# A change to a kernel

A Trainium2 kernel in raw Bass. Each change is traced through the code before it is run; then its result is given, and at the end why.

## The inputs

From the reference program:

~~~python
D_MODEL = 1024
BATCH = 1
SEQ = 1024
DEPTH = 1
DEC_BATCH = 8
DEC_SEQ = 1
PAST_LEN = 8192
PAGE_SIZE = 128
LRU_W = D_MODEL
LRU_HEADS = 16
LRU_BLOCK = LRU_W // LRU_HEADS
LRU_C = 8.0
CONV_W = 4
SSD_INNER = D_MODEL
SSD_HEADS = 16
SSD_HEAD_DIM = SSD_INNER // SSD_HEADS
SSD_GROUPS = 2
SSD_STATE = 128
SSD_CHUNK = 128
SSD_CONV_DIM = SSD_INNER + 2 * SSD_GROUPS * SSD_STATE
MIX_W = LRU_W + SSD_INNER
IN_COLS = 2 * LRU_W + SSD_INNER + SSD_CONV_DIM + SSD_HEADS
SPLITS = (LRU_W, 2 * LRU_W, 2 * LRU_W + SSD_INNER, 2 * LRU_W + SSD_INNER + SSD_CONV_DIM)
N_EXPERT_GROUPS = 4
EXPERTS_PER_GROUP = 8
N_EXPERTS = N_EXPERT_GROUPS * EXPERTS_PER_GROUP
TOP_K = 2
D_FF_EXPERT = D_MODEL // 2
MOE_BLOCK = 128
N_MOD = 6
LN_EPS = 1e-5
RMS_EPS = 1e-6
kernel_name = 'hymba_rglru_ssd_hmoe_step'
~~~

The reference program's inputs, by name, type and shape:

~~~text
x_prompt: float32 [1, 1024, 1024]
x_sample: float32 [8, 1, 1024]
c_prompt: float32 [1, 1024]
c_sample: float32 [8, 1024]
state_lru_conv: float32 [1, 8, 3, 1024]
state_lru_h: float32 [1, 8, 1024]
state_ssd_conv: float32 [1, 8, 3, 1536]
state_ssd: float32 [1, 8, 16, 64, 128]
w_ada: float32 [1, 1024, 6144]
b_ada: float32 [1, 6144]
w_in: float32 [1, 1024, 4624]
lru_conv_w: float32 [1, 4, 1024]
lru_conv_b: float32 [1, 1024]
lru_wa: float32 [1, 16, 64, 64]
lru_ba: float32 [1, 16, 64]
lru_wx: float32 [1, 16, 64, 64]
lru_bx: float32 [1, 16, 64]
lru_lambda: float32 [1, 1024]
lru_norm_g: float32 [1, 1024]
ssd_conv_w: float32 [1, 4, 1536]
ssd_conv_b: float32 [1, 1536]
ssd_dt_bias: float32 [1, 16]
ssd_a_log: float32 [1, 16]
ssd_d: float32 [1, 16]
ssd_norm_g: float32 [1, 1024]
w_out: float32 [1, 2048, 1024]
ln1_g: float32 [1, 1024]
ln1_b: float32 [1, 1024]
w_rg: float32 [1, 1024, 4]
b_rg: float32 [1, 4]
w_re: float32 [1, 1024, 32]
b_re: float32 [1, 32]
w_gate: float32 [1, 32, 1024, 512]
w_up: float32 [1, 32, 1024, 512]
w_down: float32 [1, 32, 512, 1024]
ln2_g: float32 [1, 1024]
ln2_b: float32 [1, 1024]
~~~

## The kernel

This version passes the check below. Parts that the changes do not touch are left out, as marked.

~~~python
from contextlib import ExitStack
import numpy as np
import concourse.bass as bass
from concourse import mybir
F32 = mybir.dt.float32
F32R = mybir.dt.float32r
I32 = mybir.dt.int32
U32 = mybir.dt.uint32
ALU = mybir.AluOpType
ACT = mybir.ActivationFunctionType
AX = mybir.AxisListType
P = 128
D = 1024
KT = D // P
SEQ = 1024
NT = SEQ // P
DEC = 8
CONV = 4
HEADS = 16
HD = 64
# ... lines 21 to 23 left out
COL_G, COL_Z, COL_XBC = D, 2 * D, 3 * D
# ... lines 25 to 32 left out
TE = SEQ + DEC * CONV
CH = TE // 3
S0 = SEQ + CONV - 1
# ... lines 36 to 39 left out
class Chain:
    def __init__(self, eng, sem, base=0):
        self.eng, self.sem, self.base, self.n = eng, sem, base, 0
    def __call__(self, ins):
        self.n += 1
        ins.then_inc(self.sem, 1)
        self.eng.wait_ge(self.sem, self.base + self.n)
def build_step(nc, x_prompt, x_sample, c_prompt, c_sample, state_lru_conv, state_lru_h, state_ssd_conv,
# ... lines 48 to 53 left out
    def sb(name, shape, dt=F32, scope=None):
        return (scope or ctx).enter_context(nc.sbuf_tensor(name, shape, dt))
    def dram(name, shape, dt=F32):
        return nc.dram_tensor(name, shape, dt, kind="Internal").ap()
    with ctx:
# ... lines 59 to 62 left out
        x_d = dram("x_d", [KT, P, TE])
        z_d = dram("z_d", [KT, P, TE])
        y_d = dram("y_d", [2 * KT, P, SEQ])
        acs_d = dram("acs_d", [NT, HEADS * P])
# ... lines 67 to 70 left out
        ident = sb("ident", [P, P])
        ones = sb("ones", [P, P])
        tri = sb("tri", [P, P])
        PT1 = sb("PT1", [P, KT, 42])
        yS = sb("yS", [P, 2 * KT, DEC])
        exd = sb("exd", [P, KT, 2 * DEC])
        Dch = sb("Dch", [P, KT])
# ... lines 78 to 86 left out
        PS = ctx.enter_context(nc.psum_tensor("PS", [P, 8, 512], F32))
        WORDS, SPLIT = 47640, 23936
        first = ExitStack()
        arena = sb("arena", [P, SPLIT], scope=first)
        def at(off, *dims, parts=P, base=None):
            n = int(np.prod(dims))
            a = base
            if base is None:
                a, off = (arena, off) if off < SPLIT else (upper, off - SPLIT)
            assert off + n <= a.shape[1], (off, dims)
            v = a[0:parts, off:off + n]
            if len(dims) == 2:
                v = v.rearrange("p (a b) -> p a b", a=dims[0])
            if len(dims) == 3:
# ... lines 101 to 107 stand in the diff
        ssT = sb("ssT", [P, 2, KT, 9], scope=first)
        spl = sb("spl", [P, KT, 2], scope=first)
        dtr = sb("dtr", [P, 8, NT + 1, HEADS], scope=first)
        DT, DTA, ACS, TOT, CD, DXW = [dtr[:, i, :, :] for i in range(6)]
# ... lines 112 to 118 stand in the diff
        upper_scope = ExitStack()
        upper = sb("upper", [P, WORDS - SPLIT], scope=upper_scope)
        uT = at(0, KT, TE)
        BC = at(8448, 4, TE)
        wsl = [at(12672 + 1024 * b, KT, P) for b in range(2)]
        A0 = 14720
# ... lines 125 to 127 left out
        xt.append(at(22912, D, parts=DEC))
# ... lines 129 to 131 left out
        cT = at(47128, KT, 32)
        modS = [at(o, 512) for o in (A0, 46300, 23176)]
        xb2 = [at(A0 + 1060 * b, 1060) for b in range(2)]
# ... lines 135 to 154 stand in the diff
        ho = at(A0 + 15232, D, parts=9)
        So = at(A0 + 16256, KT, P)
        acsT = at(47000, P)
        EX = at(45184, KT, P, parts=HEADS)
        itmp = at(46240, NBLK).bitcast(I32)
        dtT = [at(o, 512, parts=HEADS) for o in (23176, 47128)]
# ... lines 161 to 163 left out
        wss = [sb(f"wss{b}", [P, 2, KT, P], F32R, scope=first) for b in range(2)]
        wdts = sb("wdts", [P, 2, KT, HEADS], F32R, scope=first)
        in_first = []
        def sem(name):
            s = nc.alloc_semaphore(name)
            in_first.append(s)
            return s
        pool_gate = sem("pool_gate")
# ... lines 172 to 182 left out
        mod_stored = sem("mod_stored")
# ... lines 184 to 196 left out
        vl = sem("vector_loop_step")
        al = sem("scalar_loop_step")
        w_loaded = [sem(f"w_loaded{b}") for b in range(2)]
        uh_ready = sem("uh_ready")
        ul_ready = sem("ul_ready")
        wh_ready = [sem(f"wh_ready{b}") for b in range(2)]
        wl_ready = [sem(f"wl_ready{b}") for b in range(2)]
        proj_mm = [sem(f"proj_mm{b}") for b in range(2)]
# ... lines 205 to 208 left out
        xo_ready = [sem(f"xo_ready{b}") for b in range(2)]
        xo_stored = [sem(f"xo_stored{b}") for b in range(2)]
        cur_ready = [sem(f"cur_ready{b}") for b in range(2)]
        out_stored = sem("out_stored")
        ys_copied = sem("ys_copied")
        bcr_stored = sem("bcr_stored")
        acs_stored = sem("acs_stored")
        i_mm = sem("i_mm")
        bd_loaded = sem("bd_loaded")
        seg_ready = sem("seg_ready")
        er_ready = sem("er_ready")
        r_loaded = sem("r_loaded")
        xt_mm = sem("xt_mm")
        xd_ready = sem("xd_ready")
# ... lines 223 to 231 stand in the diff
        xw_ready = sem("xw_ready")
        st_mm = sem("st_mm")
        state_ready = sem("state_ready")
        y_mm = sem("y_mm")
        xl_copied = sem("xl_copied")
        lhist_set = sem("lhist_set")
        xlc_ready = sem("xlc_ready")
        gl_ready = sem("gl_ready")
        r_mm = sem("r_mm")
        thr_ready = sem("thr_ready")
        thi_ready = sem("thi_ready")
        la_ready = sem("la_ready")
        lt_ready = sem("lt_ready")
        la2_ready = sem("la2_ready")
        ls_ready = sem("ls_ready")
        yl_ready = sem("yl_ready")
# ... lines 248 to 259 stand in the diff
        gpsimd_once = sem("gpsimd_once")
        (IDENT_MADE, TRI_MADE, EX_MADE, _, UZ, XB2_ZEROED, XB_ZEROED, BD_ZEROED) = \
            (1, 2, 3, 6, 7, 9, 11, 13)
        win_t = w_in[0].rearrange("(k p) n -> p k n", p=P)
        wada_t = w_ada[0].rearrange("(k p) n -> p k n", p=P)
        with nc.Block() as block:
            @block.sync
            def _(sp):
                sp.dma_start(cin[0:1, :], c_prompt).then_inc(c_loaded, 16)
                sp.dma_start(cin[1:9, :], c_sample).then_inc(c_loaded, 16)
                def load_w(col, b):
                    sp.dma_start(wsl[b], win_t[:, :, bass.ds(col, P)]).then_inc(w_loaded[b], 16)
# ... lines 272 to 287 left out
                for t in range(KT):
                    sp.wait_ge(wl_ready[t % 2], t // 2 + 1)
# ... lines 290 to 294 left out
                for b in range(2):
                    sp.wait_ge(wl_ready[b], 5)
                    load_w(COL_XBC + (10 + b) * P, b)
                for r in (1, 2):
                    sp.wait_ge(mod_ready, r)
                    for g in range(4):
                        chunk = 4 * r + g
                        sp.dma_start(mod_d[:, chunk * 512:(chunk + 1) * 512], modS[r][32 * g:32 * g + 9, :])\
                            .then_inc(mod_stored, 16)
                with sp.Fori(0, 4) as i:
# ... lines 305 to 333 stand in the diff
                sp.dma_start(sample_lru_conv[0].rearrange("b k n -> (b k) n"), co[3:27, 0:D]).then_inc(out_stored, 16)
                sp.dma_start(prompt_ssd_conv[0, 0], co[0:3, D:D + XBC]).then_inc(out_stored, 16)
                sp.dma_start(sample_ssd_conv[0].rearrange("b k n -> (b k) n"), co[3:27, D:D + XBC])\
# ... lines 337 to 343 left out
                sp.wait_ge(mod_stored, 16 * 8)
            @block.gpsimd
            def _(gp):
# ... lines 347 to 375 left out
                gp.memset(uT[:, :, SEQ:TE], 0.0).then_inc(gpsimd_once, 1)
                gp.wait_ge(tensor_once, SS_MM)
                for b in range(2):
                    gp.memset(xb2[b][:, 0:3], 0.0).then_inc(gpsimd_once, 1)
                with gp.Fori(0, 4) as i:
                    for b in range(2):
                        gp.wait_ge(xo_ready[b], i + 1)
                        gp.dma_start(x_d[bass.ds(i * 2 + b, 1), :, :].rearrange("a p t -> (a p) t"),
                                     xo[b]).then_inc(xo_stored[b], 16)
                        gp.wait_ge(xo_stored[b], i * 16 + 16)
                        gp.sem_inc(pool_gate, 1)
                with gp.Fori(0, 4) as i:
                    for b in range(2):
                        gp.wait_ge(xo_ready[b], i + 7)
                        gp.dma_start(z_d[bass.ds(i * 2 + b, 1), :, :].rearrange("a p t -> (a p) t"),
                                     xo[b]).then_inc(xo_stored[b], 16)
# ... lines 392 to 437 stand in the diff
            def copy3(b):
                return PS[:, b:b + 3, 0:CH]
            @block.scalar
            def _(act):
                step = Chain(act, ac)
                for dst, src in ((prow[0:4, :], lru_conv_w[0]), (prow[4:5, :], lru_conv_b),
# ... lines 444 to 448 left out
                    act.dma_start(dst, src).then_inc(rows_loaded, 16)
                for dst, src in ((prow2[0:4, :], ssd_conv_w[0]), (prow2[4:5, :], ssd_conv_b),
                                 (prow2[5:29, :], state_ssd_conv[0].rearrange("b k n -> (b k) n"))):
                    act.dma_start(dst, src).then_inc(rows2_loaded, 16)
# ... lines 453 to 469 left out
                for t in range(NT + 1):
                    rows = P if t < NT else DEC
                    act.wait_ge(var_ready, t + 1)
                    act.activation(lnst[0:rows, t % 2, 14:15], lnst[0:rows, t % 2, 13:14], ACT.Sqrt,
                                   bias=eps[0:rows, :]).then_inc(std_ready, 1)
# ... lines 475 to 477 left out
                def conv_tile(b, r, t):
                    act.wait_ge(proj_mm[b], r + 1)
                    act.wait_ge(gpsimd_once, XB2_ZEROED)
                    act.wait_ge(conv_done[b], r)
                    act.activation(xb2[b][:, 3:3 + TE].rearrange("p (a t) -> p a t", a=3), copy3(3 * b),
                                   ACT.Copy).then_inc(px_copied[b], 1)
                    act.wait_ge(px_copied[b], r + 1)
                    rows = xb2[b][:, SEQ + 3:SEQ + 3 + 4 * DEC].rearrange("p (r k) -> p r k", k=4)
                    act.wait_ge(cur_ready[b], r + 1)
                    act.activation(rows[:, :, 0:3], cur2[b][:, 5:29].rearrange("p (r k) -> p r k", k=3),
                                   ACT.Copy).then_inc(hist_set[b], 1)
                    act.wait_ge(hist_set[b], r + 1)
                    act.activation(cso[:, bass.ds(t + KT, 1), 0:3].rearrange("p a k -> p (a k)"),
                                   xb2[b][:, SEQ:SEQ + 3], ACT.Copy).then_inc(al, 1)
                    act.activation(cso[:, bass.ds(t + KT, 1), 3:27].rearrange("p a (r k) -> p (a r) k", k=3),
                                   rows[:, :, 1:4], ACT.Copy).then_inc(al, 1)
                    act.wait_ge(al, t * 2 + 2)
# ... lines 495 to 504 stand in the diff
                    act.wait_ge(u_ready, k + 1)
                    act.wait_ge(vector_once, SAMPLE_READY)
                    act.activation(us[:, 0, k, :], uT[:, k, :], ACT.Copy).then_inc(uh_ready, 1)
                act.wait_ge(small_loaded, 64)
                act.activation(wdts[:, 0, :, :], wdt[:, :, :], ACT.Copy).then_inc(uh_ready, 1)
                def z_tile(b, i):
                    act.wait_ge(proj_mm[b], i + 7)
                    act.wait_ge(xo_ready[b], i + 6)
                    act.activation(cth[b].rearrange("p (a t) -> p a t", a=3), copy3(3 * b), ACT.Tanh,
                                   scale=0.5).then_inc(cth_ready[b], 1)
# ... lines 515 to 518 left out
                act.wait_ge(tensor_once, DTP_MM)
                act.wait_ge(mod_stored, 128)
                for a in range(2):
                    act.activation(dtT[a], PS[0:HEADS, 6 + a, :], ACT.Copy).then_inc(scalar_once, 1)
# ... lines 523 to 525 left out
                act.activation(dtr[:, 6, :, :], dtr[:, 7, :, :], ACT.Exp, scale=-1.0).then_inc(scalar_once, 1)
                act.activation(dtb[:, 1, :], dtb[:, 1, :], ACT.Exp).then_inc(scalar_once, 1)
                w_high(1, 7)
                z_tile(1, 0)
                with act.Fori(1, 3) as i:
                    for b in range(2):
                        w_high(b, i + 7)
                        z_tile(b, i)
                act.wait_ge(vector_once, DXE_IN)
                act.activation(DXW[:, 0:NT, :], DXW[:, 0:NT, :], ACT.Exp).then_inc(scalar_once, 1)
                act.activation(CD[:, 0:NT, :], TOT[:, 0:NT, :], ACT.Exp).then_inc(scalar_once, 1)
# ... lines 537 to 582 stand in the diff
                for a in range(5):
                    step(act.activation(co[:, 512 * a:512 * a + 512], PS[0:27, a, :], ACT.Copy))
                act.wait_ge(tensor_once, HO_MM)
                act.activation(ho.rearrange("p (a n) -> p a n", a=2), PS[0:9, 5:7, :], ACT.Copy).then_inc(scalar_once, 1)
                act.sem_inc(scalar_once, 1)
                act.wait_ge(tensor_once, SO_MM)
                act.activation(So, PS[:, 0:2, :].rearrange("p a (k n) -> p (a k) n", n=P), ACT.Copy).then_inc(scalar_once, 1)
            @block.tensor
            def _(pe):
                pe.wait_ge(gpsimd_once, IDENT_MADE)
# ... lines 593 to 636 left out
                for k in range(KT):
                    mm = pe.transpose(PS[:, 5, 8 * k:8 * k + 8], xt[NT][:, k * P:(k + 1) * P], ident[0:DEC, 0:DEC])
                mm.then_inc(xnT_mm, 1)
                for k in range(4, KT):
                    ada_first(k)
                pe.wait_ge(vector_once, MOD0_READY)
# ... lines 643 to 660 stand in the diff
                        for i, j in PARTS:
                            for a in range(3):
                                mm = pe.matmul(PS[:, 3 * b + a, 0:CH], wss[b][:, i, k, :], us[:, j, k, a * CH:(a + 1) * CH],
                                               start=(k == 0 and (i, j) == PARTS[0]),
                                               stop=(k == KT - 1 and (i, j) == PARTS[-1]))
                    mm.then_inc(proj_mm[b], 1)
# ... lines 667 to 703 left out
                pe.wait_ge(xo_ready[1], 6)
                project_split(1, 6)
                with pe.Fori(1, 3) as i:
                    for b in range(2):
                        pe.wait_ge(xo_ready[b], i + 6)
                        project_split(b, i + 6)
                pe.wait_ge(vector_once, DTA_READY)
                pe.wait_ge(gpsimd_once, TRI_MADE)
                pe.matmul(PS[:, 7, 0:P], tri[:, :], DTA[:, 0:NT, :], start=True, stop=True)
                pe.matmul(PS[:, 7, P:2 * P], ones[:, :], DTA[:, 0:NT, :], start=True, stop=True).then_inc(tensor_once, 1)
                pe.wait_ge(vector_once, ACS_COPIED)
                pe.transpose(PS[:, 7, 2 * P:3 * P], ACS[:, 0:NT, :].rearrange("p c h -> p (c h)"), ident[:, :])\
                    .then_inc(tensor_once, 1)
# ... lines 717 to 770 stand in the diff
                        mm = pe.matmul(PS[:, 3 + a, 0:CH], BDx, xlc[:, a * CH:(a + 1) * CH], start=True, stop=True)
                    mm.then_inc(i_mm, 1)
                pe.wait_ge(ysc_ready, NT)
                pe.wait_ge(thi_ready, NT)
                pe.wait_ge(scalar_once, DXE_READY)
                pe.transpose(PS[0:HEADS, 7, 0:DEC], DT[0:DEC, NT, :], ident[0:DEC, 0:DEC])
                pe.transpose(PS[0:HEADS, 7, DEC:2 * DEC], CD[0:DEC, NT, :], ident[0:DEC, 0:DEC]).then_inc(tensor_once, 1)
# ... lines 778 to 780 left out
                pe.wait_ge(al, 2 * (NT + XT))
# ... lines 782 to 784 left out
                pe.wait_ge(vector_once, DC_READY)
# ... lines 786 to 788 left out
                pe.wait_ge(ys_copied, NT)
                pe.wait_ge(vector_once, BCR_READY)
                for k in range(KT):
                    mm = pe.transpose(PS[0:9, 5 + k // 4, P * (k % 4):P * (k % 4) + P], hso[:, k, :], ident[:, :])
# ... lines 793 to 799 stand in the diff
                step = Chain(ve, vc)
                def log1p_exp_minus(out, x, z, s, s2, q):
                    step(ve.tensor_scalar(s, z, 2.0, None, ALU.add))
# ... lines 803 to 838 left out
                def x_norm(t, rows):
# ... lines 840 to 843 left out
                    ve.tensor_scalar(xt[t], xt[t], lnst[q, d, 12:13], lnst[q, d, 15:16], ALU.subtract, ALU.mult)\
                        .then_inc(xn_ready, 1)
                x_stats(0, P)
                for t in range(1, NT):
                    x_stats(t, P)
                    x_norm(t - 1, P)
# ... lines 850 to 858 stand in the diff
                for b in range(2):
                    w_low(b, 0)
                ve.wait_ge(ada_mm, 1)
                ve.wait_ge(xnT_mm, NT + 1)
                ve.tensor_tensor(modS[0], PS[:, 7, :], bada4[:, 0, :], ALU.add).then_inc(vector_once, 1)
                ve.wait_ge(tensor_once, SS_MM)
# ... lines 865 to 867 left out
                ve.wait_ge(gpsimd_once, UZ)
# ... lines 869 to 886 left out
                def conv(out, row, cur, st, done):
                    st(ve.tensor_scalar(out, row[:, 0:TE], cur[:, 0:1], cur[:, 4:5], ALU.mult, ALU.add))
                    for k in (1, 2):
                        st(ve.scalar_tensor_tensor(out=out, in0=row[:, k:k + TE], scalar=cur[:, k:k + 1], in1=out,
                                                   op0=ALU.mult, op1=ALU.add))
                    ve.scalar_tensor_tensor(out=out, in0=row[:, 3:3 + TE], scalar=cur[:, 3:4], in1=out,
                                            op0=ALU.mult, op1=ALU.add).then_inc(done, 1)
# ... lines 894 to 930 left out
                raw, az, s1, s2, q1 = dtr[:, 2, :, :], dtr[:, 7, :, :], dtr[:, 3, :, :], dtr[:, 4, :, :], dtr[:, 5, :, :]
# ... lines 932 to 947 left out
                ve.wait_ge(tensor_once, ACS_MM)
# ... lines 949 to 952 left out
                ve.wait_ge(vector_once, ACS_COPIED)
                ve.tensor_tensor(DXW[:, 0:NT, :], TOT[:, 0:NT, :], ACS[:, 0:NT, :], ALU.subtract).then_inc(vector_once, 1)
                ve.wait_ge(tensor_once, ACST_MM)
                ve.tensor_copy(acsT, PS[:, 7, 2 * P:3 * P]).then_inc(vector_once, 1)
                ve.wait_ge(tensor_once, DCH_MM)
                step(ve.tensor_copy(Dch[:, :], PS[:, 7, 384:384 + KT]))
                ve.wait_ge(scalar_once, DXE_READY)
# ... lines 960 to 1016 stand in the diff
                    ve.scalar_tensor_tensor(out=lt, in0=la2, scalar=1.0, in1=lt, op0=ALU.add, op1=ALU.mult)\
                        .then_inc(ls_ready, 1)
                    ve.wait_ge(thi_ready, j + 1)
                    st(ve.scalar_tensor_tensor(out=thi, in0=thi, scalar=1.0, in1=xlc, op0=ALU.add, op1=ALU.mult))
# ... lines 1021 to 1037 stand in the diff
                ve.wait_ge(tensor_once, BCR_MM)
                ve.tensor_copy(bcr, PS[0:DEC, 6, :]).then_inc(vector_once, 1)
                ve.wait_ge(tensor_once, EX_MM)
                ve.tensor_copy(exd[:, :, :], PS[:, 7, 64:192].rearrange("p (k c) -> p k c", k=KT)).then_inc(vector_once, 1)
# ... lines 1042 to 1106 left out
        def sem(name):
            return ctx.enter_context(nc.semaphore("late_" + name))
        pool_gate = sem("pool_gate")
# ... lines 1110 to 1186 left out
        vector_once = sem("vector_once")
        (RSEL_READY, A_READY, RANK_READY, _, APART_READY, CTL_READY, IDX_READY, IDXS_READY) = \
# ... lines 1189 to 1192 left out
        gpsimd_once = sem("gpsimd_once")
        ROWIDX_MADE, YS_READY, AM_READY, XG_ZEROED, PLACES_READY = 1, 2, 4, 5, 6
        with nc.Block() as block:
            @block.sync
            def _(sp):
# ... lines 1198 to 1294 left out
            def _(gp):
# ... lines 1296 to 1298 left out
                s_in = state_ssd[0].rearrange("b (k h) p n -> k (h p) b n", h=2)
                s_out = sample_ssd[0].rearrange("b (k h) p n -> k (h p) b n", h=2)
# ... lines 1301 to 1382 left out
            def _(act):
# ... lines 1384 to 1498 left out
            def _(pe):
# ... lines 1500 to 1644 left out
            def _(ve):
# ... lines 1646 to 1749 left out
                n_e, nov, bend, bstart, onesE, _ = [cnt[:, i, :] for i in range(6)]
# ... lines 1751 to 1865 left out
                def combine(t, rows):
                    q, s, d = slice(0, rows), t % RING, t % 2
                    part = f12[s][0][q, :]
# ... lines 1869 to 1928 left out
~~~

## The check

Each version is built for the chip and then run in the instruction-level simulator with its race detector on. The run must end, and the outputs must be finite and agree with the reference within bounds. A version can fail by a data race, a semaphore race, a deadlock, NaN or inf, wrong values, a read of memory that it has not written, or a refusal by the build. The simulator fills memory that was never written with NaN and refuses most reads of bytes that still belong to an earlier tile. The race detector takes semaphore waits and drains, with what follows from them, as order. Queue order serves between TensorE's matmuls and transposes, except in the row-tile case below; on another engine it does not order a compute instruction's write after an earlier compute instruction's read, whatever the distance. It also counts as data races, when nothing orders them, two engines on one PSUM bank and 32-partition quadrant, reads included; two matmuls from different row tiles of one tiling mode into one bank and quadrant; and two Pool instructions in which different Q7 cores both read or both write the same 16 partitions, the cores being counted from each operand's start partition. A wait on an engine's compute instruction covers its earlier compute instructions. Most reads of SBUF or PSUM bytes last written under another tensor's name are refused, padding included.

## Change 1, to the kernel above

~~~diff
--- before.py
+++ after.py
@@ -101,7 +101,6 @@
                 v = v.rearrange("p (a b c) -> p a b c", a=dims[0], b=dims[1])
             return v
         PT2 = sb("PT2", [P, XT, 29], scope=first)
-        cur1 = sb("cur1", [P, 42], scope=first)
         cur2 = [sb(f"cur2{b}", [P, 29], scope=first) for b in range(2)]
         cso = sb("cso", [P, KT + XT, 27], scope=first)
         hso = sb("hso", [P, KT, 9], scope=first)
@@ -112,7 +111,6 @@
         wdt = sb("wdt", [P, KT, HEADS], scope=first)
         dtb = sb("dtb", [P, 2, HEADS], scope=first)
         Dh = sb("Dh", [HEADS, 1], scope=first)
-        acur = sb("acur", [P, HEADS], scope=first)
         bada4 = sb("bada4", [P, 3, 512], scope=first)
         lnst = sb("lnst", [P, 2, 16], scope=first)
         sm = sb("sm", [P, 8, 24], scope=first)
@@ -135,20 +133,17 @@
         cacc = [at(16840 + TE * b, TE) for b in range(2)]
         cth = [at(18952 + TE * b, TE) for b in range(2)]
         xo = [at(21064 + TE * b, TE) for b in range(2)]
-        (Rb, SEG, ER) = [at(A0 + 2048 * i, HEADS, P) for i in range(3)]
-        o = A0 + 6144
-        xst, zst, xdt, xw, Sst, Sin, stmp, xD = [at(o + 1024 * i, KT, P) for i in range(8)]
-        o += 8192
-        bst = at(o, 2, P)
-        CBm = at(o + 256, NT, 2, P)
-        Btok = at(o + 2304, NT, 2, P)
-        o += 4352
-        xbl = at(o, 1060)
-        xlc, gl, thr, thi, la, lt, la2, yl = [at(o + 1060 + TE * i, TE) for i in range(8)]
-        o += 1060 + 8 * TE
-        BDa, BDx = at(o, P), at(o + P, P)
-        o += 256
-        ysC = at(o, KT, P)
+        xlc, gl, thr, thi, la, lt, yl = [at(TE * i, TE) for i in range(7)]
+        la2 = yl
+        xst = at(7 * TE, KT, P)
+        SEG, ER = [at(A0 + 2048 * i, HEADS, P) for i in range(2)]
+        zst, ysC, xw, xdt = [at(18816 + 1024 * i, KT, P) for i in range(4)]
+        S = [at(12672 + 1024 * i, KT, P) for i in range(2)]
+        BDa, BDx = [at(46300 + P * i, P) for i in range(2)]
+        CBm = at(46556, 2, P)
+        Btok = at(47128, 2, P)
+        xbl = bada4[:, :, :].rearrange("p a n -> p (a n)")[:, 0:1060]
+        wraw = [at(40832 + 2048 * b + 1024, KT, P) for b in range(2)]
         dcT = at(A0 + 12032, 2 * DEC, parts=HEADS)
         bcr = at(A0 + 12160, 4 * P, parts=DEC)
         co = at(A0 + 12672, (KT + XT) * P, parts=27)
@@ -223,9 +218,10 @@
         xst_loaded = sem("xst_loaded")
         ysc_ready = sem("ysc_ready")
         zst_loaded = sem("zst_loaded")
-        bst_ready = sem("bst_ready")
+        cb_mm = sem("cb_mm")
+        cbm_ready = sem("cbm_ready")
+        btok_ready = sem("btok_ready")
         ec_ready = sem("ec_ready")
-        sin_ready = sem("sin_ready")
         stmp_ready = sem("stmp_ready")
         segx_ready = sem("segx_ready")
         m_ready = sem("m_ready")
@@ -248,12 +244,12 @@
         yl_stored = sem("yl_stored")
         ysc_stored = sem("ysc_stored")
         tensor_once = sem("tensor_once")
-        (PT1_MM, PT2_MM, CT_MM, SS_MM, DTP_MM, DCH_MM, DT_MM, ACS_MM, ACST_MM, CB_MM, BT_MM, DC_MM, BCR_MM,
-         CO_MM, EX_MM, HO_MM, SO_MM) = range(1, 18)
+        (PT1_MM, PT2_MM, CT_MM, SS_MM, DTP_MM, DCH_MM, DT_MM, ACS_MM, ACST_MM, DC_MM, BCR_MM,
+         CO_MM, EX_MM, HO_MM, SO_MM) = range(1, 16)
         vector_once = sem("vector_once")
         (CS_READY, PT_READY, CT_READY, LAM_READY, MOD0_READY, SS_READY, SAMPLE_READY, DTE_IN, DTA_READY,
-         ACS_COPIED, DXE_IN, ACST_READY, CB_READY, BT_READY, DC_READY, BCR_READY, _) = \
-            (1, 3, 4, 5, 6, 7, 8, 9, 10, 12, 13, 14, 15, 16, 17, 18, 19)
+         ACS_COPIED, DXE_IN, ACST_READY, DC_READY, BCR_READY, _) = \
+            (1, 3, 4, 5, 6, 7, 8, 9, 10, 12, 13, 14, 15, 16, 17)
         scalar_once = sem("scalar_once")
         (CSIG_READY, LAMEXP, DTT_READY, DT_EXP, DXE_READY, HO_READY, CO_READY, SO_READY) = \
             (1, 2, 4, 6, 9, 10, 11, 12)
@@ -305,29 +301,29 @@
                     for b in range(2):
                         sp.wait_ge(wl_ready[b], i + 6)
                         load_w(i * (2 * P) + (COL_Z + b * P), b)
-                with sp.Fori(0, NT) as j:
+                for j in range(NT):
                     for b in range(2):
                         sp.wait_ge(proj_mm[b], j + 10)
-                        load_w(j * P + b * COL_G, b)
+                        col = j * P + b * COL_G
+                        sp.dma_start(wraw[b], win_t[:, :, col:col + P]).then_inc(w_loaded[b], 16)
                     sp.wait_ge(acs_stored, 16)
+                    if j > 0:
+                        sp.wait_ge(y_mm, j)
+                    sp.dma_start(SEG, acs_d[j:j + 1, :].to_broadcast([P, HEADS * P])
+                                 .rearrange("p (h l) -> p h l", h=HEADS)).then_inc(r_loaded, 16)
                     for b in range(2):
                         sp.wait_ge(xo_stored[b], 16 * 8)
-                    sp.wait_ge(xt_mm, j)
-                    sp.wait_ge(xd_ready, j)
-                    sp.dma_start(xst, x_d[:, :, bass.ds(j * P, P)].rearrange("k p t -> p k t")).then_inc(xst_loaded, 16)
-                    sp.wait_ge(seg_ready, j)
-                    sp.wait_ge(er_ready, j)
-                    sp.dma_start(Rb, acs_d[bass.ds(j, 1), :].to_broadcast([P, HEADS * P])
-                                 .rearrange("p (h l) -> p h l", h=HEADS)).then_inc(r_loaded, 16)
+                    if j > 0:
+                        sp.wait_ge(ysc_ready, j)
+                    sp.dma_start(xst, x_d[:, :, j * P:(j + 1) * P].rearrange("k p t -> p k t")).then_inc(xst_loaded, 16)
+                    sp.dma_start(zst, z_d[:, :, j * P:(j + 1) * P].rearrange("k p t -> p k t")).then_inc(zst_loaded, 16)
                     sp.wait_ge(gpsimd_once, BD_ZEROED)
-                    sp.wait_ge(i_mm, j)
+                    if j > 0:
+                        sp.wait_ge(i_mm, j)
                     for wsrc, wdst in ((lru_wa, BDa), (lru_wx, BDx)):
                         for h in range(2):
-                            sp.dma_start(wdst[HD * h:HD * (h + 1), HD * h:HD * (h + 1)],
-                                         wsrc[0, bass.ds(j * 2 + h, 1), :, :].rearrange("a i j -> (a i) j"))\
+                            sp.dma_start(wdst[HD * h:HD * (h + 1), HD * h:HD * (h + 1)], wsrc[0, 2 * j + h, :, :])\
                                 .then_inc(bd_loaded, 16)
-                    sp.wait_ge(ysc_ready, j)
-                    sp.dma_start(zst, z_d[:, :, bass.ds(j * P, P)].rearrange("k p t -> p k t")).then_inc(zst_loaded, 16)
                 sp.wait_ge(bcr_stored, 16)
                 sp.wait_ge(scalar_once, CO_READY)
                 sp.dma_start(prompt_lru_conv[0, 0], co[0:3, 0:D]).then_inc(out_stored, 16)
@@ -392,46 +388,40 @@
                         gp.wait_ge(xo_stored[b], i * 16 + 80)
                 gp.wait_ge(vector_once, ACST_READY)
                 gp.dma_start(acs_d.rearrange("c (h l) -> (c h) l", h=HEADS), acsT).then_inc(acs_stored, 16)
-                gp.wait_ge(vector_once, BT_READY)
-                gp.wait_ge(xo_stored[0], 16 * 8)
-                gp.wait_ge(xo_stored[1], 16 * 8)
+                gp.wait_ge(mod_stored, 128)
                 gp.memset(xbl[:, 0:3], 0.0).then_inc(gpsimd_once, 1)
-                gp.memset(Sst, 0.0).then_inc(gpsimd_once, 1)
+                gp.wait_ge(wl_ready[0], 10)
+                gp.memset(S[0], 0.0).then_inc(gpsimd_once, 1)
                 gp.memset(BDa, 0.0).then_inc(gpsimd_once, 1)
                 gp.memset(BDx, 0.0).then_inc(gpsimd_once, 1)
                 gp.wait_ge(gpsimd_once, XB_ZEROED)
-                with gp.Fori(0, NT) as j:
-                    gp.wait_ge(st_mm, j)
-                    gp.sem_inc(pool_gate, 1)
-                    gp.tensor_copy(bst, Btok[:, bass.ds(j, 1), :, :].rearrange("p a g n -> p (a g) n"))\
-                        .then_inc(bst_ready, 1)
-                    gp.wait_ge(state_ready, j)
-                    gp.wait_ge(y_mm, j)
-                    gp.sem_inc(pool_gate, 1)
-                    gp.tensor_copy(Sin, Sst).then_inc(sin_ready, 1)
-                    gp.tensor_tensor(stmp.rearrange("p k (h q) -> p (k h) q", h=2),
-                                     Sst.rearrange("p k (h q) -> p (k h) q", h=2),
-                                     CD[:, bass.ds(j, 1), :].rearrange("p a h -> p (a h)").unsqueeze(2)
-                                     .to_broadcast([P, HEADS, HD]), ALU.mult).then_inc(stmp_ready, 1)
-                    gp.wait_ge(xst_loaded, j * 16 + 16)
-                    gp.wait_ge(ysc_ready, j)
-                    gp.tensor_tensor(xD, xst, Dch[:, :].unsqueeze(2).to_broadcast([P, KT, P]), ALU.mult)\
-                        .then_inc(xd_ready, 1)
+                gp.wait_ge(wl_ready[1], 10)
+                for j in range(NT):
+                    s_in, s_out = S[j % 2], S[(j + 1) % 2]
+                    if j > 0:
+                        gp.wait_ge(state_ready, j)
+                        gp.wait_ge(y_mm, j)
+                        gp.sem_inc(pool_gate, 1)
+                    gp.tensor_tensor(s_out.rearrange("p k (h q) -> p (k h) q", h=2),
+                                     s_in.rearrange("p k (h q) -> p (k h) q", h=2),
+                                     CD[:, j, :].unsqueeze(2).to_broadcast([P, HEADS, HD]), ALU.mult)\
+                        .then_inc(stmp_ready, 1)
                     gp.wait_ge(er_ready, j + 1)
                     for g in range(2):
                         hs = slice(8 * g, 8 * g + 8)
                         gp.tensor_tensor(ER[:, hs, :], ER[:, hs, :],
-                                         BC[:, 2 + g:3 + g, bass.ds(j * P, P)].to_broadcast([P, 8, P]),
+                                         BC[:, 2 + g:3 + g, j * P:(j + 1) * P].to_broadcast([P, 8, P]),
                                          ALU.mult).then_inc(ec_ready, 1)
+                    gp.wait_ge(xt_mm, j + 1)
+                    gp.tensor_tensor(xst, xst, Dch[:, :].unsqueeze(2).to_broadcast([P, KT, P]), ALU.mult)\
+                        .then_inc(xd_ready, 1)
                     gp.wait_ge(ysc_ready, j + 1)
-                    gp.dma_start(y_d[KT:2 * KT, :, bass.ds(j * P, P)].rearrange("k p t -> p k t"), ysC)\
+                    gp.dma_start(y_d[KT:2 * KT, :, j * P:(j + 1) * P].rearrange("k p t -> p k t"), ysC)\
                         .then_inc(ysc_stored, 16)
                     gp.wait_ge(yl_ready, j + 1)
-                    gp.dma_start(y_d[bass.ds(j, 1), :, :].rearrange("a p t -> (a p) t"), yl[:, 0:SEQ])\
-                        .then_inc(yl_stored, 16)
-                    gp.wait_ge(ysc_stored, j * 16 + 16)
-                    gp.wait_ge(yl_stored, j * 16 + 16)
-                    gp.sem_inc(pool_gate, 1)
+                    gp.dma_start(y_d[j], yl[:, 0:SEQ]).then_inc(yl_stored, 16)
+                gp.wait_ge(ysc_stored, NT * 16)
+                gp.wait_ge(yl_stored, NT * 16)
                 gp.wait_ge(vector_once, BCR_READY)
                 gp.dma_start(bcs_d.rearrange("i (b n) -> b i n", b=DEC), bcr.rearrange("p (i n) -> p i n", i=4))\
                     .then_inc(bcr_stored, 16)
@@ -495,10 +485,10 @@
                     act.wait_ge(conv_done[b], r + 1)
                     act.wait_ge(xo_ready[b], r)
                     act.activation(cth[b], cacc[b], ACT.Tanh).then_inc(cth_ready[b], 1)
-                def w_high(b, r):
+                def w_high(b, r, raw=None):
                     act.wait_ge(w_loaded[b], r * 16 + 16)
                     act.wait_ge(proj_mm[b], r)
-                    act.activation(wss[b][:, 0, :, :], wsl[b], ACT.Copy).then_inc(wh_ready[b], 1)
+                    act.activation(wss[b][:, 0, :, :], wsl[b] if raw is None else raw, ACT.Copy).then_inc(wh_ready[b], 1)
                 for b in range(2):
                     w_high(b, 0)
                 for k in range(KT):
@@ -537,46 +527,56 @@
                 act.activation(CD[:, NT, :], DTA[:, NT, :], ACT.Exp).then_inc(scalar_once, 1)
                 for b in range(2):
                     z_tile(b, 3)
-                act.wait_ge(vector_once, BT_READY)
-                act.wait_ge(xo_stored[0], 16 * 8)
-                act.wait_ge(xo_stored[1], 16 * 8)
-                with act.Fori(0, NT) as j:
+                    w_high(b, 10, wraw[b])
+                for j in range(NT):
                     act.wait_ge(r_loaded, j * 16 + 16)
-                    act.wait_ge(y_mm, j)
-                    act.activation(ER, Rb, ACT.Exp).then_inc(er_ready, 1)
-                    act.wait_ge(seg_ready, j + 1)
-                    act.activation(SEG, SEG, ACT.Exp).then_inc(segx_ready, 1)
+                    if j > 0:
+                        act.wait_ge(y_mm, j)
+                    act.activation(ER, SEG, ACT.Exp).then_inc(er_ready, 1)
+                    act.wait_ge(cb_mm, j + 1)
+                    if j > 0:
+                        act.wait_ge(st_mm, j)
+                    act.activation(Btok, PS[:, 7, 0:2 * P].rearrange("p (g n) -> p g n", g=2), ACT.Copy)\
+                        .then_inc(btok_ready, 1)
                     act.wait_ge(proj_mm[0], j + 11)
-                    act.wait_ge(xlc_ready, j)
+                    if j > 0:
+                        act.wait_ge(xlc_ready, j)
                     act.wait_ge(gpsimd_once, XB_ZEROED)
                     act.activation(xbl[:, 3:3 + TE].rearrange("p (a t) -> p a t", a=3), copy3(0),
                                    ACT.Copy).then_inc(xl_copied, 1)
                     act.wait_ge(xl_copied, j + 1)
                     rows = xbl[:, SEQ + 3:SEQ + 3 + 4 * DEC].rearrange("p (r k) -> p r k", k=4)
-                    act.wait_ge(cur_ready[0], j + 7)
-                    act.activation(rows[:, :, 0:3], cur1[:, 18:42].rearrange("p (r k) -> p r k", k=3),
+                    act.activation(rows[:, :, 0:3], PT1[:, j, 18:42].rearrange("p (r k) -> p r k", k=3),
                                    ACT.Copy).then_inc(lhist_set, 1)
                     act.wait_ge(lhist_set, j + 1)
-                    act.activation(cso[:, bass.ds(j, 1), 0:3].rearrange("p a k -> p (a k)"),
-                                   xbl[:, SEQ:SEQ + 3], ACT.Copy).then_inc(al, 1)
-                    act.activation(cso[:, bass.ds(j, 1), 3:27].rearrange("p a (r k) -> p (a r) k", k=3),
-                                   rows[:, :, 1:4], ACT.Copy).then_inc(al, 1)
+                    act.activation(cso[:, j, 0:3], xbl[:, SEQ:SEQ + 3], ACT.Copy).then_inc(al, 1)
+                    act.activation(cso[:, j, 3:27].rearrange("p (r k) -> p r k", k=3), rows[:, :, 1:4], ACT.Copy)\
+                        .then_inc(al, 1)
+                    act.wait_ge(seg_ready, j + 1)
+                    act.activation(SEG, SEG, ACT.Exp).then_inc(segx_ready, 1)
+                    if j + 1 < NT:
+                        w_high(0, 11 + j, wraw[0])
                     act.wait_ge(proj_mm[1], j + 11)
-                    act.wait_ge(yl_ready, j)
+                    if j > 0:
+                        act.wait_ge(yl_ready, j)
                     act.activation(gl.rearrange("p (a t) -> p a t", a=3), copy3(3), ACT.Gelu_apprx_tanh)\
                         .then_inc(gl_ready, 1)
                     act.wait_ge(r_mm, j + 1)
                     act.activation(thr.rearrange("p (a t) -> p a t", a=3), copy3(0), ACT.Tanh, scale=0.5,
-                                   bias=cur1[:, 5:6]).then_inc(thr_ready, 1)
+                                   bias=PT1[:, j, 5:6]).then_inc(thr_ready, 1)
                     act.wait_ge(thr_ready, j + 1)
-                    act.wait_ge(yl_ready, j)
-                    act.activation(lt, thr, ACT.Tanh, scale=cur1[:, 7:8], bias=cur1[:, 7:8]).then_inc(lt_ready, 1)
-                    act.activation(la, thr, ACT.Exp, scale=cur1[:, 8:9], bias=cur1[:, 8:9]).then_inc(la_ready, 1)
+                    act.activation(lt, thr, ACT.Tanh, scale=spl[:, j, 0:1], bias=spl[:, j, 0:1]).then_inc(lt_ready, 1)
+                    act.activation(la, thr, ACT.Exp, scale=spl[:, j, 1:2], bias=spl[:, j, 1:2]).then_inc(la_ready, 1)
                     act.wait_ge(la_ready, j + 1)
+                    if j > 0:
+                        act.wait_ge(yl_stored, j * 16)
+                        act.wait_ge(ys_copied, j)
                     act.activation(la2, la, ACT.Square).then_inc(la2_ready, 1)
                     act.wait_ge(i_mm, j + 1)
                     act.activation(thi.rearrange("p (a t) -> p a t", a=3), copy3(3), ACT.Tanh, scale=0.5,
-                                   bias=cur1[:, 6:7]).then_inc(thi_ready, 1)
+                                   bias=PT1[:, j, 6:7]).then_inc(thi_ready, 1)
+                    if j + 1 < NT:
+                        w_high(1, 11 + j, wraw[1])
                     act.wait_ge(ls_ready, j * 2 + 1)
                     act.activation(lt, lt, ACT.Sqrt, scale=0.25).then_inc(ls_ready, 1)
                 act.wait_ge(tensor_once, CO_MM)
@@ -643,18 +643,13 @@
                 for c in range(4):
                     mm = pe.transpose(PS[:, 6, P * c:P * (c + 1)], modS[0][:, P * c:P * (c + 1)], ident[:, :])
                 mm.then_inc(tensor_once, 1)
-                def project(b, w_round):
-                    pe.wait_ge(w_loaded[b], w_round * 16 + 16)
-                    for k in range(KT):
-                        for a in range(3):
-                            mm = pe.matmul(PS[:, 3 * b + a, 0:CH], wsl[b][:, k, :], uT[:, k, a * CH:(a + 1) * CH],
-                                           start=(k == 0), stop=(k == KT - 1))
-                    mm.then_inc(proj_mm[b], 1)
                 PARTS = ((0, 0), (0, 1), (1, 0))
-                def project_split(b, w_round, by_slice=False):
+                def project_split(b, w_round, by_slice=False, half_way=None):
                     pe.wait_ge(wh_ready[b], w_round + 1)
                     pe.wait_ge(wl_ready[b], w_round + 1)
                     for k in range(KT):
+                        if half_way is not None and k == KT // 2:
+                            chunk_products(half_way)
                         if by_slice:
                             pe.wait_ge(uh_ready, k + 1)
                             pe.wait_ge(ul_ready, k + 1)
@@ -717,54 +712,50 @@
                 for b in range(2):
                     pe.wait_ge(xo_ready[b], 9)
                     project_split(b, 9)
+                def chunk_products(j):
+                    part = slice(j * P, (j + 1) * P)
+                    if j > 0:
+                        pe.wait_ge(ysc_ready, j)
+                    for g in range(2):
+                        pe.matmul(PS[:, 6, P * g:P * g + P], BC[:, g, part], BC[:, 2 + g, part], start=True, stop=True)
+                    for g in range(2):
+                        mm = pe.transpose(PS[:, 7, P * g:P * g + P], BC[:, g, part], ident[:, :])
+                    mm.then_inc(cb_mm, 1)
                 pe.wait_ge(xo_ready[0], 10)
-                pe.wait_ge(xo_ready[1], 10)
-                for c in range(NT):
-                    for g in range(2):
-                        n = 2 * c + g
-                        mm = pe.matmul(PS[:, n // 4, P * (n % 4):P * (n % 4) + P], BC[:, g, c * P:(c + 1) * P],
-                                       BC[:, 2 + g, c * P:(c + 1) * P], start=True, stop=True)
-                mm.then_inc(tensor_once, 1)
-                pe.wait_ge(vector_once, CB_READY)
-                for c in range(NT):
-                    for g in range(2):
-                        n = 2 * c + g
-                        mm = pe.transpose(PS[:, n // 4, P * (n % 4):P * (n % 4) + P], BC[:, g, c * P:(c + 1) * P],
-                                          ident[:, :])
-                mm.then_inc(tensor_once, 1)
-                pe.wait_ge(vector_once, BT_READY)
-                pe.wait_ge(vector_once, ACST_READY)
-                with pe.Fori(0, NT) as j:
-                    pe.wait_ge(thr_ready, j)
-                    project(0, j + 10)
+                for j in range(NT):
+                    if j > 0:
+                        pe.wait_ge(thr_ready, j)
+                    project_split(0, j + 10, half_way=j)
                     pe.wait_ge(xst_loaded, j * 16 + 16)
-                    pe.wait_ge(ysc_ready, j)
+                    pe.wait_ge(cbm_ready, j + 1)
+                    pe.wait_ge(btok_ready, j + 1)
                     for k in range(KT):
                         mm = pe.transpose(PS[:, 6 + k // 4, P * (k % 4):P * (k % 4) + P], xst[:, k, :], ident[:, :])
                     mm.then_inc(xt_mm, 1)
-                    pe.wait_ge(thi_ready, j)
-                    project(1, j + 10)
+                    if j > 0:
+                        pe.wait_ge(thi_ready, j)
+                    else:
+                        pe.wait_ge(xo_ready[1], 10)
+                    project_split(1, j + 10)
                     pe.wait_ge(xw_ready, j + 1)
-                    pe.wait_ge(bst_ready, j + 1)
                     for g in range(2):
-                        mm = pe.matmul(PS[:, 6 + g, :], bst[:, g, :],
+                        mm = pe.matmul(PS[:, 6 + g, :], Btok[:, g, :],
                                        xw[:, 4 * g:4 * g + 4, :].rearrange("p k c -> p (k c)"), start=True, stop=True)
                     mm.then_inc(st_mm, 1)
                     pe.wait_ge(bd_loaded, j * 64 + 64)
-                    pe.wait_ge(gpsimd_once, BD_ZEROED)
                     pe.wait_ge(xlc_ready, j + 1)
+                    pe.wait_ge(xl_copied, j + 1)
                     for a in range(3):
                         mm = pe.matmul(PS[:, a, 0:CH], BDa, xlc[:, a * CH:(a + 1) * CH], start=True, stop=True)
                     mm.then_inc(r_mm, 1)
                     pe.wait_ge(m_ready, j * 2 + 2)
                     pe.wait_ge(ec_ready, j * 2 + 2)
-                    pe.wait_ge(sin_ready, j + 1)
                     pe.wait_ge(state_ready, j + 1)
                     for h in range(HEADS):
                         k, q = h // 2, HD * (h % 2)
                         dst = PS[q:q + HD, 6 + k // 4, P * (k % 4):P * (k % 4) + P]
                         pe.matmul(dst, xdt[:, k, q:q + HD], SEG[:, h, :], start=True, stop=False)
-                        mm = pe.matmul(dst, Sin[:, k, q:q + HD], ER[:, h, :], start=False, stop=True)
+                        mm = pe.matmul(dst, S[j % 2][:, k, q:q + HD], ER[:, h, :], start=False, stop=True)
                     mm.then_inc(y_mm, 1)
                     pe.wait_ge(gl_ready, j + 1)
                     for a in range(3):
@@ -793,7 +784,7 @@
                 mm.then_inc(tensor_once, 1)
                 pe.wait_ge(scalar_once, CO_READY)
                 for k in range(KT):
-                    mm = pe.transpose(PS[:, k // 4, P * (k % 4):P * (k % 4) + P], Sst[:, k, :], ident[:, :])
+                    mm = pe.transpose(PS[:, k // 4, P * (k % 4):P * (k % 4) + P], S[0][:, k, :], ident[:, :])
                 mm.then_inc(tensor_once, 1)
             @block.vector
             def _(ve):
@@ -850,9 +841,10 @@
                 x_stats(NT, DEC)
                 x_norm(NT - 1, P)
                 x_norm(NT, DEC)
-                def w_low(b, r):
+                def w_low(b, r, raw=None):
                     ve.wait_ge(wh_ready[b], r + 1)
-                    ve.tensor_tensor(wss[b][:, 1, :, :], wsl[b], wss[b][:, 0, :, :], ALU.subtract).then_inc(wl_ready[b], 1)
+                    ve.tensor_tensor(wss[b][:, 1, :, :], wsl[b] if raw is None else raw, wss[b][:, 0, :, :],
+                                     ALU.subtract).then_inc(wl_ready[b], 1)
                 ve.wait_ge(bada_loaded, 64)
                 step(ve.tensor_scalar(bada4[64:128, 0, :], bada4[64:128, 0, :], 1.0, None, ALU.add))
                 step(ve.tensor_scalar(bada4[0:64, 2, :], bada4[0:64, 2, :], 1.0, None, ALU.add))
@@ -960,57 +952,50 @@
                 step(ve.tensor_tensor(DXW[:, 0:NT, :], DXW[:, 0:NT, :], DT[:, 0:NT, :], ALU.mult))
                 for b in range(2):
                     z_tile(b, 3)
-                ve.wait_ge(tensor_once, CB_MM)
-                ve.wait_ge(mod_stored, 128)
-                ve.wait_ge(gpsimd_once, TRI_MADE)
-                ve.tensor_tensor(CBm.rearrange("p c g l -> p (c g) l"),
-                                 PS[:, 0:4, :].rearrange("p a (n l) -> p (a n) l", l=P),
-                                 tri[:, :].unsqueeze(1).to_broadcast([P, 2 * NT, P]), ALU.mult).then_inc(vector_once, 1)
-                ve.wait_ge(tensor_once, BT_MM)
-                ve.tensor_copy(Btok.rearrange("p c g n -> p (c g) n"),
-                               PS[:, 0:4, :].rearrange("p a (n l) -> p (a n) l", l=P)).then_inc(vector_once, 1)
+                    w_low(b, 10, wraw[b])
                 ve.wait_ge(gpsimd_once, XB_ZEROED)
-                ve.wait_ge(xo_stored[0], 16 * 8)
-                ve.wait_ge(xo_stored[1], 16 * 8)
                 def per_head(x, j):
-                    return x[:, bass.ds(j, 1), :].rearrange("p a h -> p (a h)").unsqueeze(2)
+                    return x[:, j, :].unsqueeze(2)
                 def heads(x):
                     return x.rearrange("p k (h q) -> p (k h) q", h=2)
-                with ve.Fori(0, NT) as j:
-                    st = Chain(ve, vl, j * 14 + 36)
-                    ve.wait_ge(thi_ready, j)
-                    st(ve.tensor_copy(cur1[:, :], PT1[:, bass.ds(j, 1), :].rearrange("p a c -> p (a c)")))
-                    ve.tensor_copy(cur1[:, 7:9], spl[:, bass.ds(j, 1), :].rearrange("p a c -> p (a c)"))\
-                        .then_inc(cur_ready[0], 1)
-                    st(ve.tensor_copy(acur[:, :], ACS[:, bass.ds(j, 1), :].rearrange("p a h -> p (a h)")))
-                    ve.wait_ge(r_loaded, j * 16 + 16)
-                    ve.wait_ge(y_mm, j)
+                st = Chain(ve, vl, 36)
+                for j in range(NT):
+                    ve.wait_ge(er_ready, j + 1)
                     for h in range(HEADS):
-                        ins = ve.tensor_scalar(SEG[:, h, :], Rb[:, h, :], acur[:, h:h + 1], 0.0, ALU.subtract, ALU.min)
+                        ins = ve.tensor_scalar(SEG[:, h, :], SEG[:, h, :], ACS[:, j, h:h + 1], 0.0, ALU.subtract, ALU.min)
                     ins.then_inc(seg_ready, 1)
-                    ve.wait_ge(segx_ready, j + 1)
-                    for g in range(2):
-                        ve.tensor_tensor(SEG[:, 8 * g:8 * g + 8, :], SEG[:, 8 * g:8 * g + 8, :],
-                                         CBm[:, bass.ds(j, 1), g, :].to_broadcast([P, 8, P]),
-                                         ALU.mult).then_inc(m_ready, 1)
+                    ve.wait_ge(cb_mm, j + 1)
+                    ve.tensor_tensor(CBm, PS[:, 6, 0:2 * P].rearrange("p (g l) -> p g l", g=2),
+                                     tri[:, :].unsqueeze(1).to_broadcast([P, 2, P]), ALU.mult).then_inc(cbm_ready, 1)
                     ve.wait_ge(lhist_set, j + 1)
                     ve.wait_ge(al, j * 2 + 26)
-                    ve.wait_ge(cur_ready[0], j + 7)
-                    conv(xlc, xbl, cur1, st, xlc_ready)
+                    conv(xlc, xbl, PT1[:, j, :], st, xlc_ready)
                     ve.wait_ge(xt_mm, j + 1)
+                    if j == 0:
+                        ve.wait_ge(xo_stored[0], 16 * 8)
+                        ve.wait_ge(xo_stored[1], 16 * 8)
                     xps = PS[:, 6:8, :].rearrange("p a (h q) -> p (a h) q", q=HD)
                     st(ve.tensor_tensor(heads(xdt), xps, per_head(DT, j).to_broadcast([P, HEADS, HD]), ALU.mult))
                     ve.tensor_tensor(heads(xw), xps, per_head(DXW, j).to_broadcast([P, HEADS, HD]), ALU.mult)\
                         .then_inc(xw_ready, 1)
+                    ve.wait_ge(segx_ready, j + 1)
+                    ve.wait_ge(cbm_ready, j + 1)
+                    for g in range(2):
+                        ve.tensor_tensor(SEG[:, 8 * g:8 * g + 8, :], SEG[:, 8 * g:8 * g + 8, :],
+                                         CBm[:, g:g + 1, :].to_broadcast([P, 8, P]), ALU.mult).then_inc(m_ready, 1)
+                    if j + 1 < NT:
+                        w_low(0, 11 + j, wraw[0])
                     ve.wait_ge(st_mm, j + 1)
                     ve.wait_ge(stmp_ready, j + 1)
-                    ve.tensor_tensor(Sst, stmp, PS[:, 6:8, :].rearrange("p a (k c) -> p (a k) c", c=P), ALU.add)\
+                    s_out = S[(j + 1) % 2]
+                    ve.tensor_tensor(s_out, s_out, PS[:, 6:8, :].rearrange("p a (k c) -> p (a k) c", c=P), ALU.add)\
                         .then_inc(state_ready, 1)
                     ve.wait_ge(y_mm, j + 1)
                     ve.wait_ge(xd_ready, j + 1)
                     ve.wait_ge(zst_loaded, j * 16 + 16)
-                    ve.wait_ge(ysc_stored, j * 16)
-                    st(ve.tensor_tensor(ysC, xD, PS[:, 6:8, :].rearrange("p a (k c) -> p (a k) c", c=P), ALU.add))
+                    if j > 0:
+                        ve.wait_ge(ysc_stored, j * 16)
+                    st(ve.tensor_tensor(ysC, xst, PS[:, 6:8, :].rearrange("p a (k c) -> p (a k) c", c=P), ALU.add))
                     ve.scalar_tensor_tensor(out=ysC, in0=ysC, scalar=0.5, in1=zst, op0=ALU.mult, op1=ALU.mult)\
                         .then_inc(ysc_ready, 1)
                     ve.wait_ge(la2_ready, j + 1)
@@ -1021,17 +1006,16 @@
                     ve.wait_ge(ls_ready, j * 2 + 2)
                     st(ve.tensor_tensor(lt, lt, thi, ALU.mult))
                     st(ve.memset(la[:, S0 - 1:TE:CONV], 0.0))
-                    st(ve.tensor_copy(lt[:, S0 - 1:TE:CONV], cur1[:, 10:18]))
+                    st(ve.tensor_copy(lt[:, S0 - 1:TE:CONV], PT1[:, j, 10:18]))
                     st(ve.tensor_tensor_scan(thr, la, lt, 0.0, ALU.mult, ALU.add))
-                    st(ve.tensor_copy(hso[:, bass.ds(j, 1), 0:1].rearrange("p a c -> p (a c)"), thr[:, SEQ - 1:SEQ]))
-                    st(ve.tensor_copy(hso[:, bass.ds(j, 1), 1:9].rearrange("p a c -> p (a c)"), thr[:, S0:TE:CONV]))
+                    st(ve.tensor_copy(hso[:, j, 0:1], thr[:, SEQ - 1:SEQ]))
+                    st(ve.tensor_copy(hso[:, j, 1:9], thr[:, S0:TE:CONV]))
                     ve.wait_ge(gl_ready, j + 1)
-                    ve.wait_ge(yl_stored, j * 16)
                     ve.tensor_tensor(yl, thr, gl, ALU.mult).then_inc(yl_ready, 1)
                     ve.wait_ge(yl_ready, j + 1)
-                    ve.tensor_copy(yS[:, bass.ds(j, 1), :].rearrange("p a c -> p (a c)"), yl[:, S0:TE:CONV])\
-                        .then_inc(ys_copied, 1)
-                    assert st.n == 14, st.n
+                    ve.tensor_copy(yS[:, j, :], yl[:, S0:TE:CONV]).then_inc(ys_copied, 1)
+                    if j + 1 < NT:
+                        w_low(1, 11 + j, wraw[1])
                 ve.wait_ge(ys_copied, NT)
                 ve.wait_ge(tensor_once, DC_MM)
                 ve.tensor_copy(dcT, PS[0:HEADS, 7, 0:2 * DEC]).then_inc(vector_once, 1)
~~~

### Trace

**Step 1. Inventory, in diff order.**
- `cur1` and `acur` are removed. PT1, `spl` and ACS are read directly instead.
- Arena: xlc, gl, thr, thi, la, lt and yl go to 0..7392, `la2 = yl`, and xst to 7392..8416. SEG and ER take 14720..18816; zst, ysC, xw and xdt take 18816..22912. S[0] and S[1] lie at 12672 and 13696, BDa/BDx at 46300..46556, CBm at 46556..46812, Btok at 47128..47384. xbl lies in bada4, and wraw at 41856 and 43904.
- Semaphores: cb_mm, cbm_ready and btok_ready are new; bst_ready and sin_ready go. `tensor_once` and `vector_once` are renumbered.
- sync: unrolled loop, weights into wraw, acs rows straight into SEG, xst and zst together.
- gpsimd: new memset waits, ping-pong S, xst scaled in place.
- scalar: `w_high` into the loop, ER from SEG, Btok from bank 7.
- tensor: `project` becomes `project_split`; `chunk_products` writes banks 6 and 7.
- vector: CBm per chunk, SEG in place, `w_low` in the loop, new chain base.

**Step 2. Counts.** `tensor_once` has 15 names for `range(1, 16)`. `vector_once` has 15 names and 15 values; ACST_READY stays 14, two increments vanish, so DC_READY=15 and BCR_READY=16. Pool: xbl is 10, S[0] 11, BDa 12, BDx 13, matching XB_ZEROED and BD_ZEROED. `al` is 24 after twelve conv tiles; trip 0 raises it to 26, trip 7 to 40, which fits `al, j * 2 + 26` and `2 * (NT + XT)`. The chain on `vl` starts at 36 and then counts continuously, so the lost steps do not matter.

**Step 3. Old owners of low memory.** uT is 0..8448 and xst ends at 8416. Its printed readers make `us`; the loop projections now read `us`, and all activity writing 0..8416 follows proj_mm 10 or waits downstream of it. Any further uT reader in left-out lines cannot be seen. S[0] is exactly wsl[0] (12672..13696) and S[1] is wsl[1]. Pool waits `wl_ready[0], 10` before the memset and `wl_ready[1], 10` before S[1]; w_low round 9 is the last wsl reader, and it waits for w_high.

**Step 4. Is CD written before Pool's first multiply?** BT_READY used to cover it. Now no state_ready wait exists at j=0. But Pool's z store loop waits `xo_ready[b], i + 7`, reaching 10 at i=3. That count comes from vector's `z_tile(b, 3)`, placed after `ve.wait_ge(scalar_once, DXE_READY)` and the Dch copy. CD and Dch are both ordered.

**Step 5. High memory.** modS[1] is 46300..46812, under BDa, BDx and CBm. Pool waits `mod_stored, 128`. Vector lost its own wait, but before CBm it waits `er_ready, 1`, from scalar, which had waited `mod_stored, 128` before dtT. Btok lies on dtT[1]; PE read that before cb_mm. xbl needs 1060 of bada4's 1536 words, and the mod adds are finished once stored. EX starts at 45184 and wraw ends at 44928. The `us` line and lines near 125 to 163 are left out, so their offsets cannot be checked here.

**Step 6. SEG and ER.** SEG overlies xb2, ER the cacc buffers. The SEG DMA waits `acs_stored`, which Pool starts after xo_stored 128, later than both z_tile(·,3). Trip j>0 waits `y_mm, j`, the last reader of SEG. Scalar reads SEG for ER and raises er_ready; vector waits `er_ready, j + 1` before overwriting it. segx_ready then precedes the mask multiplies. xdt and xw overlie xo: `if j == 0` waits xo_stored 128. zst follows xo_stored too.

**Step 7. Weight handshake, values.** j=0: proj_mm=10, wraw loaded, w_loaded=176; `w_high(b, 10, ...)` waits 176 and proj_mm 10. PE round 10 needs wh and wl of 11. j=3: scalar's `w_high(0, 14)` needs w_loaded[0] 240, from sync's trip 4, after proj_mm[0]≥14. Sync can leave trip 3, since it needs proj_mm 13 on both sides, y_mm 3, ysc_ready 3 and i_mm 3, all from trip 2. Vector's w_low(0,14) stands after xw_ready and m_ready; PE's round 13 on side 1 does not wait on it, since its wl_ready[1] count comes from w_low(1,13) at the end of vector's trip 2. Overwriting wraw waits for the projection, which had waited for both readers.

**Step 8. Is there a cycle in the trip?** PE trip j, half way through, waits ysc_ready j, a product of trip j-1. It raises cb_mm; vector makes CBm needing only er_ready, and scalar makes Btok before waiting on proj_mm[0]. PE then gets cbm_ready and btok_ready. Scalar waits seg_ready, given before vector blocks on lhist_set. Round j+10 on side 1 needs w_low(1) at the end of vector's trip j-1, which needs nothing of PE's trip j. No cycle appears.

**Step 9. PSUM.** chunk_products sits between k=3 and k=4 of banks 0..2. The zero region is one bank per quadrant, as the Trainium skill's PSUM page states, so starts in banks 6 and 7 leave those sums alone. Bank 6 is read by vector and bank 7 by scalar after cb_mm; both are awaited before the xst transposes. st_mm follows xw_ready, the y products follow state_ready, and the next chunk follows ysc_ready. At j=0 `xo_ready[0], 10` puts the Dch and acsT reads of bank 7 behind. For banks 0..2, r_mm follows xl_copied, and the next projection follows thr_ready. Banks 3..5 use gl_ready and thi_ready.

**Step 10. Ping-pong state.** Trip 0: S[1] = S[0]·CD, vector adds the product, PE reads S[0]. Trip 1: Pool waits state_ready 1 and y_mm 1 before writing S[0]. Trip 7 writes S[0], which the final transpose reads. PE's first read of S[0] follows state_ready, which follows stmp_ready, which follows the memset.

**Step 11. Aliases and in-place.** la2 shares yl: scalar waits `yl_stored, j * 16` and `ys_copied, j` before Square; vector writes yl after its own la2 read, with ls_ready between. xst is scaled after `xt_mm, j + 1`, read by vector after xd_ready, reloaded after ysc_ready. xlc is rewritten by conv; vector saw thi_ready in the trip before, which covers r_mm and i_mm. gl, thr and lt come after yl_ready j. CBm's rewrite follows y_mm j, which covers m_ready.

**Step 12. DMA counts and operands.** Four block loads give 64 per trip, gated by i_mm. y_d stores have one in flight per semaphore. Later co, dcT, bcr, ho and So lie where `us` probably is, and each is written after PE products past the last projection. PT1 columns 5, 6 and 10..18 equal the former cur1 copy, and spl replaces columns 7 and 8. Shapes such as `CBm[:, g:g+1, :]` broadcast to [P,8,P] agree. All starts are partition 0.

**Step 13. Weighing.** No fault stands on the printed lines. The riskiest new access is Pool's unguarded read of CD at j=0, closed by `gp.wait_ge(xo_ready[b], i + 7)` behind vector's DXE_READY wait. The remaining risk is in hidden offsets around `us` and wraw. The forecast is a pass.

Verdict before the run: it passes the check (chance of passing: 83 in 100).

### Result

The version passed the check. It also gave the right result on a Trainium2 chip.

## Why change 1 passed

A near version failed with a data race:

~~~text
PsumBankConflict: PSUM bank conflict (core 0): DVE READ(PS) and the earlier Activation READ(PS) both use PSUM bank 6, partitions 0-31, and nothing orders them: the earlier instruction is Activation instruction #152 and engine DVE is only synchronized with Activation instructions through #151.
Prior Instruction I-772 : ACT Activation wait:S[cb_mm]>=1 out=[dt.float32@upper_set+23192:[[23704, 128], [1, 256]]] in=[dt.float32@PS_set+3328:[[4096, 128], [1, 256]], 0, 1, 0] func=ActivationFunctionType.Copy  update:S[btok_ready]++1
[cut]
~~~

From that version to this one:

~~~diff
--- before.py
+++ after.py
@@ -537,5 +537,5 @@
                     if j > 0:
                         act.wait_ge(st_mm, j)
-                    act.activation(Btok, PS[:, 6, 2 * P:4 * P].rearrange("p (g n) -> p g n", g=2), ACT.Copy)\
+                    act.activation(Btok, PS[:, 7, 0:2 * P].rearrange("p (g n) -> p g n", g=2), ACT.Copy)\
                         .then_inc(btok_ready, 1)
                     act.wait_ge(proj_mm[0], j + 11)
@@ -720,5 +720,5 @@
                         pe.matmul(PS[:, 6, P * g:P * g + P], BC[:, g, part], BC[:, 2 + g, part], start=True, stop=True)
                     for g in range(2):
-                        mm = pe.transpose(PS[:, 6, P * (2 + g):P * (3 + g)], BC[:, g, part], ident[:, :])
+                        mm = pe.transpose(PS[:, 7, P * g:P * g + P], BC[:, g, part], ident[:, :])
                     mm.then_inc(cb_mm, 1)
                 pe.wait_ge(xo_ready[0], 10)
~~~

The place most easily broken is right after `cb_mm`. One increment releases two engines that nothing orders against each other: vector builds `CBm` from `PS[:, 6, 0:2 * P]`, and scalar fills `Btok`. In this version scalar reads `PS[:, 7, 0:2 * P]`, where `chunk_products` now puts the transposes, so the two reads use different banks.

In the near version the transposes and the `Btok` copy used columns 256 to 511 of bank 6. The message shows this copy: it waits `S[cb_mm]>=1`, reads `PS_set+3328` (6·512 + 256) and updates `btok_ready`. The other side is only "DVE READ(PS)" in bank 6, likely the `CBm` multiply. Disjoint columns did not help.

The deciding rule is stated by the message and by the Trainium skill's PSUM page: two engines in one bank and 32-partition quadrant conflict, reads against reads included.

Sharing bank 7 with the other work stays ordered. PE waits `cbm_ready` and `btok_ready` before the `xst` transposes overwrite banks 6 and 7. In the next trip `ysc_ready` holds `chunk_products` until vector has read the y products. At j=0, `xo_ready[0], 10` comes from vector after its `acsT` and `Dch` reads of bank 7.

The trace in hindsight. The forecast was right. Step 9 decided it: "Bank 6 is read by vector and bank 7 by scalar after cb_mm". It gave the separation but not the read-against-read rule that makes it necessary, and step 13 ranked the `CD` read as riskiest instead.

Step 12 is false at "All starts are partition 0": the block loads with h=1 write from partition 64, as do the y products with q=64.

Step 6's "xdt and xw overlie xo" is incomplete: xw starts at 20864, inside `cth[1]`, which ends at 21064. SEG and ER split at 16768, while `xb2` ends at 16840.

Step 7's "j=7 loads none further" holds only for `w_high` and `w_low`: sync's trip 7 still loads round 17 into both `wraw` buffers.

Steps 3, 5 and 12 left `uT` readers, hidden offsets and the place of `us` open; the pass settles these for the checker.

To carry over. When one semaphore increment releases two engines to read PSUM results, check that their reads lie in different banks or quadrants, or that a wait orders them; disjoint columns of one bank are not enough.
